# A change to a kernel

A Trainium2 kernel in Tile. Each change is traced through the code before it is run; then its result is given, and at the end why.

## The inputs

From the reference program:

~~~python
D_MODEL = 1024
BATCH = 1
SEQ = 1024
DEPTH = 2
CTX_LEN = 256
GRID_W = 64
D_GROUP = D_MODEL // 4
HG_HEADS = 4
HG_DK = D_GROUP // HG_HEADS
HG_DV = D_GROUP // HG_HEADS
HG_CHUNK = 16
RET_HEADS = 4
RET_DK = D_GROUP // RET_HEADS
RET_DV = D_GROUP // RET_HEADS
RET_CHUNK = 64
ROPE_BASE = 10000.0
GDN_HEADS = 4
GDN_DK = D_GROUP // GDN_HEADS
GDN_DV = D_GROUP // GDN_HEADS
GDN_CHUNK = 64
CONV_K = 3
S5_GROUP = 16
S5_GROUPS = D_GROUP // S5_GROUP
S5_STATE = 64
D_FF = 4 * D_MODEL
N_MOD = 6
EPS = 1e-6
LB_FLOOR = 1e-30
IN_SIZES = (D_GROUP, D_GROUP, D_GROUP, 2 * D_GROUP,
            D_GROUP, D_GROUP, D_GROUP, D_GROUP,
            3 * D_GROUP, D_GROUP, 2 * GDN_HEADS, 2 * GDN_HEADS,
            D_GROUP)
D_IN = sum(IN_SIZES)
kernel_name = 'hybrid_parallel_heads_dit_block'
F32 = jnp.float32
_first_inputs = setup_inputs
_narrow_inputs = setup_inputs
~~~

## The kernel

This version passes the check below. Parts that the changes do not touch are left out, as marked.

~~~python
import math
import numpy as np
import concourse.bass as bass
import concourse.tile as tile
from concourse import mybir
F32 = mybir.dt.float32
F32R = mybir.dt.float32r
AF = mybir.ActivationFunctionType
ALU = mybir.AluOpType
MULT, ADD, SUB = ALU.mult, ALU.add, ALU.subtract
L, D, T, TC, TL = 2, 1024, 1280, 256, 1024
EPS = 1e-6
def host_consts():
    f = np.float32
# ... lines 15 to 23 stand in the diff
    c['lmask'] = np.stack(lm, 1)
    rel = (np.arange(128)[None] - i[:, None]).astype(f)
    c['relp'] = np.stack([np.maximum(rel, 0), np.maximum(-rel, 0)], 1).astype(f)
    c['relm'] = np.stack([rel >= 0, rel <= 0], 1).astype(f)
    q = np.arange(128, dtype=f)
    c['qidx'] = np.broadcast_to(np.stack([q + 1, 128 - q])[None], (128, 2, 128)).astype(f).copy()
    c['kidx'] = np.stack([127 - q, q], 1).astype(f)
    half = 32
    inv = (10000.0 ** (-np.arange(half, dtype=np.float64) / half)).astype(f)
    ang = (np.arange(T, dtype=f)[:, None] * inv[None]).astype(np.float64)
    cos, sin = np.cos(ang).T, np.sin(ang).T
    c['rtab'] = np.stack([np.concatenate([cos, cos, cos, cos], 0), np.concatenate([-sin, sin, -sin, sin], 0)], 1)
    return {k: np.ascontiguousarray(v.astype(f)) for k, v in c.items()}
class K:
    pass
def bc(ap, shape):
    return ap.to_broadcast(shape)
def load_const(k, name):
    a = k.I[name]
    t = k.cpool.tile(list(a.shape), F32, name='c_' + name)
    k.nc.sync.dma_start(t, a)
    k.c[name] = t
    return t
def mx(k, name):
    tag, bufs = k.mxt
# ... lines 49 to 89 stand in the diff
    live = []
    for g in gens:
        live = [g] + live
        live = [x for x in live if next(x, live) is not live]
        yield
    while live:
        live = [x for x in live if next(x, live) is not live]
        yield
# ... lines 98 to 106 left out
Y2 = (slice(0, 64), slice(64, 128))
XY = ((0, 0), (1, 1), (0, 1), (1, 0))
def hgrn(k, l, need_ctx):
    nc = k.nc
    tp = k.tp
# ... lines 112 to 119 left out
    def products(key, query, other=0):
        z = QZ[zi[0] % 2]
        zi[0] += 1
        n, two, s = query.shape[1:]
        for y in range(2):
            nc.scalar.activation(z[Y2[y], y].rearrange('p (b two s) -> p b two s', two=two, s=s), query[Y2[y]], AF.Copy)
        ps = mx(k, 'hg_pa')
# ... lines 127 to 131 left out
        k.pace('hp', m)
        return ps.rearrange('p (b i) -> p b i', i=64)
    def stage1(sg):
        t0 = sg * 256
        full = need_ctx or sg > 0
        F = tp.tile([128, 2, 2, 256], F32, name='hg_f', tag='hg_f', bufs=1)
        nc.sync.dma_start(F.rearrange('p d k t -> p (d k) t'),
                          k.z[l][2:6, :, t0:t0 + 256].rearrange('k p t -> p k t'))
# ... lines 140 to 149 left out
        if full:
            q = tp.tile([128, 512], F32, name='hg_q', tag='hg_q', bufs=1)
            nc.sync.dma_start(q.rearrange('p (k t) -> p k t', k=2),
                              k.z[l][0:2, :, t0:t0 + 256].rearrange('k p t -> p k t'))
# ... lines 154 to 159 left out
            nc.vector.tensor_tensor(Q, bc(q[:, None, :], [128, 2, 512]), F.rearrange('p d k t -> p d (k t)'), op=MULT)
# ... lines 161 to 164 left out
            nc.vector.tensor_tensor(AD, ps, bc(k.c['dmask'][:, None, :], [128, 8, 64]), op=MULT)
        Tt = F.rearrange('p d k t -> p (d k t)')
        for li, s in enumerate((1, 2, 4, 8, 16, 32, 64)):
            nb = 256 // s
            if full:
                kp = tp.tile([128, 512], F32, name='hg_kp', tag='hg_kp', bufs=2)
                nc.scalar.activation(kp.rearrange('p (b two s) -> p b two s', two=2, s=s), pick(KK, s, 0, 512, 0), AF.Copy)
                ps = products(kp, pick(Q, s, 0, 512, 1), s // 64)
                if s < 64:
                    nc.vector.copy_predicated(AD, bc(k.c['lmask'].bitcast(mybir.dt.uint32)[:, li, None, :], [128, 8, 64]), ps)
                else:
                    for x in range(2):
                        nc.scalar.activation(A[Y2[x], :, 1 - x], ps[Y2[x]], AF.Copy)
# ... lines 178 to 180 left out
            t2 = Tt.rearrange('p (b two) -> p b two', two=2)
            nc.vector.tensor_tensor(Tn, t2[:, :, 0], t2[:, :, 1], op=MULT)
            kv4 = KK.rearrange('p d (b two s) -> p d b two s', two=2, s=s)
            sh = [128, nb, s]
            nc.gpsimd.tensor_tensor(kv4[:, 0, :, 0, :], kv4[:, 0, :, 0, :], bc(tv[:, 0, :, 1:2], sh), op=MULT)
            nc.gpsimd.tensor_tensor(kv4[:, 1, :, 1, :], kv4[:, 1, :, 1, :], bc(tv[:, 1, :, 0:1], sh), op=MULT)
            if full:
                qv4 = Q.rearrange('p d (b two s) -> p d b two s', two=2, s=s)
                nc.vector.tensor_tensor(qv4[:, 0, :, 1, :], qv4[:, 0, :, 1, :], bc(tv[:, 0, :, 0:1], sh), op=MULT)
                nc.vector.tensor_tensor(qv4[:, 1, :, 0, :], qv4[:, 1, :, 0, :], bc(tv[:, 1, :, 1:2], sh), op=MULT)
# ... lines 191 to 194 left out
        for c in range(2):
            ps = mx(k, 'hg_pt')
            for h2 in range(2):
                for d in range(2):
                    m = nc.tensor.transpose(ps[:, (h2 * 2 + d) * 128:(h2 * 2 + d) * 128 + 128],
                                            KK[:, d, h2 * 256 + c * 128:h2 * 256 + c * 128 + 128], k.c['ident'])
            k.pace('ht', m)
            kt = tp.tile([128, 2, 2, 2, 64], F32, name='hg_kt', tag='hg_kt', bufs=2)
            nc.scalar.activation(kt.rearrange('p k d y e -> p (k d y e)'), ps, AF.Copy)
            kts.append(kt)
        yield
        ps = mx(k, 'hg_pk')
# ... lines 207 to 214 left out
        k.pace('hk', m)
        nc.scalar.activation(SB[:, sg * 2:sg * 2 + 2].rearrange('p c k v -> p (c k v)'), ps[:, 256:512], AF.Copy)
# ... lines 217 to 229 left out
        ps = mx(k, 'hg_po')
# ... lines 231 to 242 left out
        k.pace('ho', m)
        OQ = OQs[sg] = tp.tile([128, 2, 2, 256], F32, name='hg_oq', tag='hg_oq', bufs=4)
        nc.scalar.activation(OQ[:, 0].rearrange('p k t -> p (k t)'), ps, AF.Copy)
        nc.vector.tensor_copy(OQ[:, 1].rearrange('p k t -> p (k t)'), Q[:, 1])
    def chain(c):
        p = bwd_next(c, 2, 10)
        if p is None:
            return
        for tl in range(2):
            nc.vector.scalar_tensor_tensor(SB[:, c, tl], SB[:, p, tl], CD[:, 1, tl, c:c + 1], SB[:, c, tl],
                                           op0=MULT, op1=ADD)
    def stage3(sg):
        O, Qb = OQs[sg][:, 0], OQs[sg][:, 1]
        ps = mx(k, 'hg_po').rearrange('p (k t) -> p k t', k=2)
# ... lines 257 to 262 left out
        k.pace('h3', m)
        nc.vector.tensor_tensor(O[:, :, :n * 128], O[:, :, :n * 128], ps[:, :, :n * 128], op=ADD)
        yield
        yield from gnorm(k, l, O, 6, sg, 256 * EPS, k.hgg[:, l:l + 1], 0)
# ... lines 267 to 271 left out
    for sg in range(1, 5):
# ... lines 273 to 275 left out
    yield from piped([stage3(sg) for sg in range(4, 0, -1)])
# ... lines 277 to 285 left out
    S = k.tp.tile([128, 10, 2, 2, 64], F32, name='rt_S', tag='rt_S')
# ... lines 287 to 320 left out
        kt = k.tp.tile([128, 2, 2, 256], F32, name='rt_kt', tag='rt_kt', bufs=1)
# ... lines 322 to 344 left out
        for tl in range(2):
# ... lines 346 to 386 left out
    yield from piped([stage1(sg) for sg in range(NS)])
    for c in range(9, 1, -1):
        chain(c, bwd_next(c, 2, 10), 1)
    yield from piped([stage2(sg) for sg in range(0 if need_ctx else 1, NS)])
def hg_params(k):
    nc = k.nc
    p = k.cpool
# ... lines 394 to 398 left out
    nc.vector.tensor_tensor(e, lg, bc(m[:, None, :], [128, 2, 4]), op=SUB)
# ... lines 400 to 402 left out
    nc.vector.tensor_tensor(e, e, bc(m[:, None, :], [128, 2, 4]), op=MULT)
# ... lines 404 to 416 left out
def ret_params(k):
    nc = k.nc
    p = k.cpool
# ... lines 420 to 431 left out
def ret_tables(k, l):
    nc = k.nc
    c = {}
    for n in ('relp', 'relm', 'qidx', 'kidx'):
        a = k.I[n]
        c[n] = k.tp.tile(list(a.shape), F32, name='c_' + n, tag=dict(relp='rt_xs', relm='rt_x', qidx='rt_x').get(n, 'rp_' + n),
# ... lines 438 to 444 left out
        for tl in range(2):
# ... lines 446 to 464 left out
def host_consts_gdn():
    f = np.float32
    c = {}
    k, p = np.arange(128)[:, None] % 64, np.arange(64)[None]
    c['gtri'] = np.stack([k <= p, k > p, k >= p, k < p, k >= 0 * p], 1).astype(f)
    j, i = np.arange(128)[:, None] % 64, np.arange(64)[None]
    c['gmask'] = np.stack([j <= i, j >= i], 1).astype(f)
    return {k: np.ascontiguousarray(v.astype(f)) for k, v in c.items()}
# ... lines 473 to 483 left out
def gdn_params(k):
    nc = k.nc
    p = k.cpool
# ... lines 487 to 497 left out
    k.gdg = p.tile([128, 2], F32, name='gdg5')
    nc.vector.tensor_scalar(k.gdg, t, 0.5, None, op0=MULT)
# ... lines 500 to 508 left out
def gdn_conv(k, l, need_ctx, kq, vp):
    nc = k.nc
    cv = lambda nm, i: (vp if i == 'v' else kq).tile([128, T], F32, name=nm, tag='gd_cv', bufs=3 if i == 'v' else k.ncv)
    gs = lambda nm, sh: k.gs.tile(sh, F32, name=nm, tag=nm, bufs=1)
    tk = lambda: kq.tile([128, 512], F32, name='gd_tk', tag='gd_tk', bufs=k.ntk)
    g = k.g
    row = {'q': 14, 'k': 16, 'v': 18}
    kv = k.kv[l]
    order = [(n, tl) for tl in range(2) for n in 'kq'] + [('v', 0), ('v', 1)]
    first = lambda nm: TC if nm == 'q' and not need_ctx else 0
    loaded = {}
    def load(i):
        if i < 6:
            nm, tl = order[i]
            t0 = first(nm)
            p, bufs = (vp, 1) if nm == 'v' else (kq, 2)
            x = loaded[nm, tl] = p.tile([128, T], F32, name='gd_xi', tag='gd_xi', bufs=bufs)
            nc.sync.dma_start(x[:, t0:], k.z[l][row[nm] + tl][:, t0:])
    load(0)
    def conv(nm, tl):
        t0 = first(nm)
# ... lines 530 to 533 left out
        nc.scalar.activation(y[:, t0:], x[:, t0:], AF.Copy, scale=w(1, 1))
        xl, yl = [t[:, TC:].rearrange('p (r w) -> p r w', w=64) for t in (x, y)]
        for a in range(3):
            for b in range(3):
# ... lines 538 to 543 left out
                if a == 1 and t0 == 0:
# ... lines 545 to 548 left out
        nc.scalar.activation(th[:, t0:], y[:, t0:], AF.Tanh, scale=0.5)
        nc.vector.scalar_tensor_tensor(y[:, t0:], th[:, t0:], 1.0, y[:, t0:], op0=ADD, op1=MULT)
        if nm != 'v':
            sq = cv('gd_x', nm)
            nc.scalar.activation(sq[:, t0:], y[:, t0:], AF.Square)
            nc.sync.dma_start(kv[t0 // 64:, :, 'kq'.index(nm) + 2, tl].rearrange('n p c -> p n c'),
                              y[:, t0:].rearrange('p (n c) -> p n c', c=64))
            return t0, y, sq
        return t0, y, None
    def tokens(nm, tl, y):
        t = cv('gd_x', nm)
        for c0 in (0, 4, 8):
            n = min(4, 10 - c0) * 128
            pt = mx(k, 'gd_pt')
            for c in range(0, n, 128):
                nc.tensor.transpose(pt[:, c:c + 128], y[:, c0 * 128 + c:c0 * 128 + c + 128], k.c['ident'])
            nc.scalar.activation(t[:, c0 * 128:c0 * 128 + n], pt[:, :n], AF.Copy)
        t = t.rearrange('p (n y c) -> p n y c', n=10, y=2)
# ... lines 567 to 575 stand in the diff
        for c in range(20):
            for r in Y2:
                nc.tensor.matmul(pk[r, c:c + 1], sq[r, c * 64:c * 64 + 64], k.c['gtri'][r, 4, 0:1], start=True, stop=True)
        nc.vector.tensor_scalar(ssk[:, tl], pk[:, 0:20], 4 * EPS, None, op0=ADD)
        nc.gpsimd.tensor_tensor(rk[:, tl], ssk[:, tl], k.mhalf[:, :20], op=ALU.pow)
# ... lines 581 to 592 stand in the diff
            na = 2 if c0 * 64 >= t0 else 1
            for i in range(4):
                c = slice((c0 + i) * 64, (c0 + i) * 64 + 64)
                for a in range(na):
                    for r in Y2:
                        nc.tensor.matmul(v[r, i, a], ky[r, c], (ky, qy)[a][r, c], start=True, stop=True)
            t = tk().rearrange('p (n a c) -> p n a c', n=4, a=2)
            nc.vector.tensor_tensor(t[:, :, 0], v[:, :, 0], bc(k.c['gtri'][:, None, 1], [128, 4, 64]), op=MULT)
            if na == 2:
                nc.scalar.activation(t[:, :, 1], v[:, :, 1], AF.Copy)
            for a in range(na):
                nc.sync.dma_start(k.kk[l][c0:c0 + 4, :, a, tl].rearrange('n p c -> p n c'), t[:, :, a])
        yield
    for tl in range(2):
# ... lines 607 to 609 left out
def gdn_stats(k, l):
    nc = k.nc
    g = k.g
    gs = lambda nm, sh: k.gs.tile(sh, F32, name=nm, tag=nm, bufs=1)
# ... lines 614 to 619 left out
    ST = gs('gd_st', [128, 4, 20, 2, 2])
    la, be, s1, s2 = (ST[:, i] for i in range(4))
    rk, ssk = g['rk'], g['ssk']
    rks = gs('gd_rks', [128, 20, 2, 2])
    ri = tmp('gd_ri', [128, 20, 2])
    def by_step(dst, src, d):
        if d == 0:
            nc.vector.tensor_copy(dst(slice(0, 20)), src(slice(0, 20)))
        else:
            for s in (slice(0, 4), slice(4, 20)):
                nc.vector.tensor_copy(dst(s), rev(src(s), 1))
    for d in range(2):
        by_step(lambda s: la[:, s, :, d], lambda s: AB[:, s, 0, :, d], d)
        by_step(lambda s: be[:, s, :, d], lambda s: AB[:, s, 1, :, d], d)
        by_step(lambda s: rks[:, s, :, d], lambda s: rk[:, :, s].rearrange('p h c -> p c h'), d)
    fl = lambda a: a.rearrange('p c h d -> p c (h d)')
    f2 = lambda a: a.rearrange('p c h d -> p (c h d)')
    nc.vector.tensor_tensor(fl(la), fl(la), bc(k.gdt[:, l, None, :], [128, 20, 4]), op=ADD)
# ... lines 638 to 642 left out
    nc.vector.tensor_tensor(fl(la), fl(la), bc(k.gna[:, l, None, :], [128, 20, 4]), op=MULT)
    nc.scalar.activation(f2(be), f2(be), AF.Tanh, scale=0.5)
    nc.vector.tensor_scalar(f2(be), f2(be), 0.5, 0.5, op0=MULT, op1=ADD)
    B2 = gs('gd_B2', [128, 20, 2, 2])
# ... lines 647 to 653 left out
    nc.vector.tensor_tensor(ri, rk.rearrange('p h c -> p c h'), ssk.rearrange('p h c -> p c h'), op=MULT)
    by_step(lambda s: s1[:, s, :, 1], lambda s: ri[:, s], 1)
    pg = mx(k, 'gd_g')
    pgv = pg[:, 0:320].rearrange('p (a c h d) -> p a c h d', a=4, c=20, h=2)
    for d in range(2):
        for a, m in enumerate(((0, 1, 4), (2, 3, 4))[d]):
            for r in Y2:
                nc.tensor.matmul(pgv[r, a, :, :, d], k.c['gtri'][r, m], la[r, :, :, d], start=True, stop=True)
    GE = gs('gd_ge3', [128, 3, 20, 2, 2])
    nc.scalar.activation(GE.rearrange('p a c h d -> p (a c h d)'), pg[:, 0:240], AF.Exp)
    Gp = gs('gd_gp', [128, 20, 2, 2])
    nc.vector.tensor_copy(f2(Gp), pg[:, 0:80])
    eg1 = gs('gd_eg1', [128, 20, 2, 2])
# ... lines 667 to 670 left out
    g.update(s1=s1, s2=s2, B2=B2, Gp=Gp, eg1=eg1, ekd=GE[:, 1], ctot=GE[:, 2])
def gdn_main(k, l, need_ctx, fp):
# ... lines 673 to 680 left out
    sc = lambda a, st: bc(a[:, st].rearrange('p h d -> p (h d)')[:, :, None], [128, 4, 64])
    Sst = []
    def front(b0):
        full = need_ctx or b0 >= 4
# ... lines 685 to 690 left out
        tiles = [(M, k.kk[l][:, :, 0])]
# ... lines 692 to 698 left out
        for d in range(2):
            E = early('gd_E', half, 2)
            ef = E.rearrange('p n h c -> p (n h c)')
            pG = mx(k, 'gd_pg')
            gp = bc(by_chunk(Gp, d)[:, :, :, None], half)
            nc.vector.tensor_tensor(E, bc(k.c['dmask'][:, None, None, :], half), gp, op=MULT)
            nc.tensor.matmul(pG, k.c['halves'], ef, start=True, stop=True)
# ... lines 706 to 713 left out
            nc.gpsimd.tensor_tensor(M[:, d], M[:, d], bc(by_chunk(B2, d)[:, :, :, None], half), op=MULT)
            if full:
                nc.vector.tensor_tensor(A[:, d], A[:, d], bc(k.c['gmask'][:, d, None, None], half), op=MULT)
# ... lines 717 to 719 left out
        blk = lambda y, b: (slice(64 * y + 32 * b, 64 * y + 32 * b + 32), slice(32 * b, 32 * b + 32), (2 * y + b) * 16)
# ... lines 721 to 729 left out
        for j in range(1, 31):
            sh = [nl, 31 - j, j]
            u = tmp[:nl, :(31 - j) * j].rearrange('p (r c) -> p r c', c=j)
            eng.tensor_tensor(u, bc(TL[:nl, j + 1:, j:j + 1], sh), bc(TL[:nl, j:j + 1, :j], sh), op=MULT)
# ... lines 734 to 751 left out
    def back(w):
        M, TT, XX = w['M'], w['TT'], w['XX']
        Yn = k.tp.tile([128, 2, BS, 2, 32], F32, name='gd_Yn', tag='gd_Yn', bufs=1)
        pY = mx(k, 'gd_py')
        v = pY.rearrange('p (d s h c) -> p d s h c', s=4, h=2, d=2)
        for s in range(BS):
            for h2 in range(2):
                for d in range(2):
                    for y in range(2):
                        lo, hi = slice(64 * y, 64 * y + 32), slice(64 * y + 32, 64 * y + 64)
                        rhs = TT[hi, 0, s, h2, 32:64] if d == 0 else XX[hi, s, h2]
                        nc.tensor.matmul(v[lo, d, s, h2], M[hi, d, s, h2, 0:32], rhs, start=True, stop=True)
        for y in range(2):
            lo = slice(64 * y, 64 * y + 32)
            nc.scalar.activation(Yn[lo].rearrange('p d s h c -> p (d s h c)'), pY[lo], AF.Copy)
        pZ = mx(k, 'gd_pz')
        v = pZ.rearrange('p (d s h c) -> p d s h c', s=4, h=2, d=2)
        for s in range(BS):
            for h2 in range(2):
                for d in range(2):
                    for y in range(2):
                        lo, hi = slice(64 * y, 64 * y + 32), slice(64 * y + 32, 64 * y + 64)
# ... lines 774 to 778 left out
        for y in range(2):
            lo, hi = slice(64 * y, 64 * y + 32), slice(64 * y + 32, 64 * y + 64)
            nc.scalar.activation(TT[lo, 0, :, :, 32:64], v[lo, 0], AF.Copy)
            nc.scalar.activation(TT[hi, 1, :, :, 0:32], v[hi, 1], AF.Copy)
    def step(st, i, w):
        full = need_ctx or st >= 4
        TT = w['TT']
        at = (i, BS - 1 - i)
# ... lines 787 to 791 left out
        s3 = lambda a: bc(a[:, st][:, :, :, None], [128, 2, 2, 64])
        S = Sst[-1] if st else None
# ... lines 794 to 798 left out
        if st:
# ... lines 800 to 804 left out
            k.pace('g1', m)
# ... lines 806 to 812 left out
        p2 = mc(k, 'gd_p2')
        u = p2[:, 0:256].rearrange('p (h d c) -> p h d c', h=2, d=2)
# ... lines 815 to 818 left out
        k.pace('g2', m)
# ... lines 820 to 823 left out
        if st < 19:
            v3 = p2[:, 256:512].rearrange('p (h d c) -> p h d c', h=2, d=2)
# ... lines 826 to 829 left out
            k.pace('g3', m)
# ... lines 831 to 838 left out
        if full:
# ... lines 840 to 849 left out
            k.pace('go', m)
            OE = tile_('gd_OE', [128, 2, 2, 64], 2)
            nc.scalar.activation(OE.rearrange('p h d c -> p (h d c)'), po[:, 0:256], AF.Copy)
            for d in range(2):
                c0 = chunk_of(st, d) * 64
                nc.sync.dma_start(k.og[l][d, :, :, c0:c0 + 64].rearrange('h p c -> p h c'), OE[:, :, d])
# ... lines 856 to 864 left out
            with k.tc.high_priority(offset=k.chainprio):
                step(b * BS + i, i, fr[b])
            yield
def gdn_out(k, l, need_ctx):
    nc = k.nc
    def out(sg):
        o = [k.tp.tile([128, 2, 256], F32, name='gd_o', tag='rt_x', bufs=3) for d in range(2)]
# ... lines 872 to 878 stand in the diff
    g = lambda n: np.asarray(inp[n])
    dup = lambda a: np.concatenate([a, a], 0)
    gp = lambda a: dup(a.transpose(3, 0, 1, 2))
    dt = np.broadcast_to(g('s5_log_dt')[..., None], (2, 2, 16, 64))
    o['s5base'] = np.stack([gp(g('s5_lam_re')), gp(g('s5_lam_im')), gp(dt)], 1)
    b = [dup(g(n).transpose(2, 0, 1, 3)) for n in ('s5_b_re', 's5_b_im')]
    c = [dup(g(n).transpose(3, 0, 1, 2)) for n in ('s5_c_re', 's5_c_im')]
# ... lines 886 to 889 left out
def s5_params(k):
    nc = k.nc
    p = k.cpool
# ... lines 893 to 900 left out
        return k.tp.tile([128, 64], F32, name=f'sb{n_[0]}', tag=f'sb{n_[0]}', bufs=1)
# ... lines 902 to 929 left out
    C3 = float(2 * np.pi - C1 - C2)
# ... lines 931 to 937 left out
        sg = 1.0 if i % 4 == 1 else -1.0
# ... lines 939 to 967 left out
    for n in (1, 2, 4):
        sh = [128, 64, n]
        ar, ai = bc(PR[:, :, n:n + 1], sh), bc(PI[:, :, n:n + 1], sh)
# ... lines 971 to 978 left out
    for i, (t, b, sg) in enumerate(((PR, PI, 1.0), (PI, PR, -1.0))):
# ... lines 980 to 1014 left out
    k.s5.update(d=dg[:, 0], hb=hb)
# ... lines 1016 to 1021 left out
def s5_tables(k, l):
# ... lines 1023 to 1026 left out
    for qi in range(4):
        q4 = slice(4 * qi, 4 * qi + 4)
# ... lines 1029 to 1045 left out
        for d in range(2):
            f_r, f_i = bc(fr[:, d, :, None], sh), bc(fi[:, d, :, None], sh)
# ... lines 1048 to 1067 left out
                nc.tensor.transpose(ps[:, g * 128:g * 128 + 128], ee[:, g].rearrange('p s c -> p (s c)'), k.c['ident'])
# ... lines 1069 to 1123 left out
def s5(k, l, need_ctx):
    nc = k.nc
    tp = k.tp
# ... lines 1127 to 1138 left out
        for (t0, nn, n0) in ((0, 32, 0), (TC, 128, 32)):
# ... lines 1140 to 1144 left out
                    m = nc.tensor.transpose(ps[:nn, si * 128:si * 128 + 128], src, k.c['ident'])
# ... lines 1146 to 1156 left out
    def quarter(qi):
        tl, hq = qi // 2, qi % 2
# ... lines 1159 to 1169 left out
        for d in range(2):
# ... lines 1171 to 1186 left out
            t1, t2 = (tile_('s5_t1', [128, 2, NB], 's5_t1', 3) for _ in range(2))
# ... lines 1188 to 1190 left out
            V.tensor_tensor(t2, pp[0], sn, op=MULT)
            V.tensor_tensor(xr, xr, t1, op=ADD)
            G.tensor_tensor(xi, xi, t2, op=SUB)
            for ri in range(2):
                for g in range(2):
                    x = XX[ri][:, g]
                    V.tensor_tensor_scan(x, bc(r8[:, d, g:g + 1], [128, NB]), x, 0.0, op0=MULT, op1=ADD)
            cs, sn = PC[:, d, :, :N1], PS[:, d, :, :N1]
            xr, xi = (XX[ri][:, :, :N1] for ri in range(2))
            t1, t2 = (tile_('s5_t3', [128, 2, NB], 's5_t1', 3)[:, :, :N1] for _ in range(2))
            G.tensor_tensor(t1, xi, sn, op=MULT)
            G.tensor_tensor(t2, xr, sn, op=MULT)
# ... lines 1203 to 1206 left out
            cuts = ((slice(0, N1), slice(1, NB)),) if d == 0 else ((slice(0, 31), slice(0, 31)), (slice(31, N1), slice(32, NB)))
            for y in range(2):
                for a, b in cuts:
                    o = [H[r, y::2, b] if d == 0 else rev(H[r, y::2, b], 2) for r in Y2]
                    V.tensor_tensor(o[0], xr[Y2[y], :, a], t1[Y2[y], :, a], op=SUB)
                    V.scalar_tensor_tensor(o[1], xi[Y2[y], :, a], -1.0, t2[Y2[y], :, a], op0=MULT, op1=SUB)
        if hq == 0:
            YYs[tl] = tile_('s5_yy', [128, 8, NB])
        for g2 in range(2):
            ps = mx(k, 's5_py')
# ... lines 1217 to 1223 left out
            k.pace('sy', m)
            g0 = 4 * hq + 2 * g2
            nc.scalar.activation(YYs[tl][:, g0:g0 + 2, lo:],
                                 ps[:, 0:2 * NB].rearrange('p (g n) -> p g n', g=2)[:, :, lo:], AF.Copy)
# ... lines 1228 to 1230 left out
    def finish(tl):
        YY = YYs[tl]
        for (t0, nn, n0) in segs:
            W = W_()
            for g4 in range(2):
                ps = mx(k, 's5_pw')
                for g in range(4):
                    m = nc.tensor.transpose(ps[:nn, g * 128:g * 128 + 128], YY[:, g4 * 4 + g, n0:n0 + nn], k.c['ident'])
                k.pace('sw', m)
                nc.scalar.activation(rev(W[:nn, :, g4 * 4:g4 * 4 + 4, :], 1).rearrange('p t g c -> p g t c'),
                                     ps[:nn].rearrange('p (g t c) -> p g t c', g=4, t=8), AF.Copy)
            for t4 in range(2):
                ps = mx(k, 's5_pu')
                for t in range(4):
                    m = nc.tensor.transpose(ps[:, t * nn:t * nn + nn], W[:nn, t4 * 4 + t].rearrange('p g c -> p (g c)'),
                                            k.c['ident'][:nn, :nn])
                k.pace('su', m)
                vw = lambda a: a[:, tl, t0:t0 + 8 * nn].rearrange('p (n t) -> p t n', t=8)[:, t4 * 4:t4 * 4 + 4]
                V.scalar_tensor_tensor(vw(XG), vw(UT), s['d'][:, l, tl:tl + 1],
                                       ps[:, 0:4 * nn].rearrange('p (t n) -> p t n', t=4), op0=MULT, op1=ADD)
    blocks = ([(0, 256)] if need_ctx else []) + [(256, 512), (768, 512)]
    def gelu(tl):
        for (b0, bn) in blocks:
            x = XG[:, tl, b0:b0 + bn]
            a = tile_('s5_th', [128, 512], bufs=3)[:, :bn]
            nc.scalar.activation(a, x, AF.Square)
# ... lines 1257 to 1260 left out
    yield from piped([quarter(qi) for qi in range(4)])
    GW = tile_('s5_gw', [128, 2, 256], 's5_h', 2)
    nc.sync.dma_start(GW, k.I['s5glu'][:, l])
    for m in range(2):
        for (b0, bn) in blocks:
            ps = mx(k, 's5_pg')
# ... lines 1267 to 1269 left out
            k.pace('sg', mm)
# ... lines 1271 to 1288 left out
    tl = lambda a: a.reshape(2, 8, 128, -1).transpose(0, 2, 1, 3)
# ... lines 1290 to 1300 left out
def split_st(k, st, shape):
    nc = k.nc
    hi = k.wp.tile(shape, F32R, name='w_hi', tag='w_hi', bufs=k.wb[1])
    lo = k.wp.tile(shape, F32R, name='w_lo', tag='w_lo', bufs=k.wb[1])
    fl = lambda a: a.rearrange({2: 'p a -> p a', 3: 'p a b -> p (a b)', 4: 'p a b c -> p (a b c)'}[len(shape)])
    nc.scalar.activation(fl(hi), fl(st), AF.Copy)
# ... lines 1307 to 1310 left out
def split_w(k, src, shape):
    st = k.wp.tile(shape, F32, name='w_st', tag='w_st', bufs=k.wb[0])
    k.nc.sync.dma_start(st, src)
    return split_st(k, st, shape)
# ... lines 1315 to 1327 left out
def modulation(k, l, r, mp, wtag, tag='mo'):
# ... lines 1329 to 1332 left out
    for kt in range(8):
        for j in range(4):
# ... lines 1335 to 1337 left out
            nc.tensor.matmul(ps[32 * j:32 * j + 2], k.csil[:, kt], w[:, (j % q) * 512:(j % q) * 512 + 512],
                             start=(kt == 0), stop=(kt == 7), tile_position=(0, 32 * j))
# ... lines 1340 to 1345 left out
    for q in range(4):
        nc.tensor.transpose(pt[:, q * 128:q * 128 + 128], MR[:, q * 128:q * 128 + 128], k.c['ident'])
# ... lines 1348 to 1357 left out
def square(k, acc, x, kt, b0, bn):
    nc = k.nc
    a = acc[:, b0:b0 + bn]
    if kt == 0:
        nc.scalar.activation(a, x, AF.Square)
        return
    sq = k.np_.tile([128, 512], F32, name='nr_sq', tag='t2', bufs=k.nt2)[:, :bn]
    nc.scalar.activation(sq, x, AF.Square)
    eng = nc.gpsimd if kt in k.sqp else nc.vector
# ... lines 1367 to 1383 stand in the diff
    s = 1 if b0 == 0 else 0
    sl = slice(b0, b0 + bn)
    rb = rnorm(k, acc, b0, bn)
    for kt in range(8):
        hi, lo = H[kt]
        u = k.np_.tile([128, 512], F32, name='nm_u', tag='t2', bufs=k.nt2)[:, :bn]
        nc.vector.tensor_tensor(u, X(kt)[:, sl], rb[:, :bn], op=MULT)
        a = k.mod[l][:, s, (part + 1) * 8 + kt:(part + 1) * 8 + kt + 1]
        b = k.mod[l][:, s, part * 8 + kt:part * 8 + kt + 1]
        if kt in k.nva:
# ... lines 1394 to 1396 left out
        nc.scalar.activation(hi[:, sl], u, AF.Copy)
        eng = nc.gpsimd if kt in k.nlp else nc.vector
        eng.tensor_tensor(lo[:, sl], u, hi[:, sl].bitcast(F32), op=SUB)
def evict(k, out, ps):
# ... lines 1401 to 1403 left out
    else:
        k.nc.scalar.activation(out, ps, AF.Copy)
def proj_steps(k, l, H, rows, need_ctx):
    nc = k.nc
    def weights(row):
        if row in ('h', 'r'):
# ... lines 1410 to 1415 left out
        for kt in range(8):
# ... lines 1417 to 1428 left out
    def outs(row):
# ... lines 1430 to 1433 left out
        return [(b0, bn, bn, k.z[l][row, :, b0:b0 + bn]) for b0, bn in (ALL if need_ctx or row in CTX_ROWS else LAT)]
    if rows[0] == k.rowsA[0] and 'h' not in rows[:2]:
        W = [weights(r) for r in rows[:2]]
        for b in ALL:
            for r, w in zip(rows[:2], W):
                for o in outs(r):
                    if b[0] <= o[0] < b[0] + b[1]:
                        yield from product(r, w, *o)
        k.rows_done.update(rows[:2])
        rows = rows[2:]
    for r in rows:
        w = weights(r)
        for o in outs(r):
            yield from product(r, w, *o)
        k.rows_done.add(r)
def pace(k, i, m):
    with k.tc.issue_after(m.ins), k.tc.high_priority(offset=-k.lowprio):
        for _ in range(k.npace.get(i, 0)):
            next(k.filler, None)
# ... lines 1453 to 1464 left out
        k.tp, k.mxt = tp, (tag, k.nps[tag])
# ... lines 1466 to 1480 left out
def load_a(k, l, kts, pool, nt, blocks, pair):
# ... lines 1482 to 1484 left out
    for kt, (b0, bn) in [(kt, b) for b in blocks for kt in kts] if few else [(kt, b) for kt in kts for b in blocks]:
        sc = 0.25 if kt >= 6 else 1.0
        if True:
            at = pool.tile([128, 512], F32, name='at', tag='t2', bufs=nt)
            sl = slice(b0, b0 + bn)
            nc.sync.dma_start(at[:, :bn], k.a[l][kt, :, sl])
            nc.scalar.activation(A[kt][0][:, sl], at[:, :bn], AF.Copy, scale=sc)
# ... lines 1492 to 1494 left out
def w_out(k, l, A, blocks, start, done, few=False):
# ... lines 1496 to 1498 left out
    def weights(m):
        for c in [[i for i in kts if i // 4 == j] for j in sorted({i // 4 for i in kts})]:
            hi, lo = split_w(k, k.I['w_o'][l, m, :, c[0]:c[-1] + 1], [128, len(c), 128])
            W.update({(m, kt): (hi[:, j], lo[:, j]) for j, kt in enumerate(c)})
    def product(m, b0, bn):
# ... lines 1504 to 1506 left out
        sl = slice(b0, b0 + bn)
        yield from mm3(k, ps[:, :bn], [W[m, kt] + (A[kt][0][:, sl], A[kt][1][:, sl]) for kt in kts])
# ... lines 1509 to 1511 left out
    if few:
        a, n = kts[0], len(kts)
        for m in range(0, 8, 2):
# ... lines 1515 to 1518 left out
            W.update({(m + i, a + j): (hi[:, i, j], lo[:, i, j]) for i in range(2) for j in range(n)})
        for b0, bn in blocks:
            for m in range(8):
                yield from product(m, b0, bn)
        return
    for m in range(8):
        weights(m)
        for b0, bn in blocks:
            yield from product(m, b0, bn)
def mlp(k, l, H, X, blocks, final):
# ... lines 1529 to 1532 left out
    def up(W, hid, b0, bn):
        hi, lo = hid
        sl = slice(b0, b0 + bn)
# ... lines 1536 to 1538 left out
        r = k.xp.tile([128, 512], F32, name='up_r', tag='t2', bufs=k.nt2)
        q = k.xp.tile([128, 512], F32, name='up_q', tag='t2', bufs=k.nt2)
        nc.scalar.activation(r[:, :bn], ps[:, :bn], AF.Relu)
        nc.gpsimd.tensor_tensor(q[:, :bn], r[:, :bn], r[:, :bn], op=MULT)
        nc.scalar.activation(hi[:, sl], q[:, :bn], AF.Copy)
# ... lines 1544 to 1546 left out
    def down(hs, ws, m, b0, bn):
        s = 1 if b0 == 0 else 0
        sl = slice(b0, b0 + bn)
        ps = mmt(k, 'dn_ps')
        c = slice((m % 4) * 128, (m % 4) * 128 + 128)
# ... lines 1552 to 1556 left out
    for f in range(0, 32, 2):
# ... lines 1558 to 1569 left out
        if prev is not None:
# ... lines 1571 to 1583 left out
def program(k):
    from contextlib import ExitStack
    nc, tc = k.nc, k.tc
    with ExitStack() as es:
        pool = lambda st, name, **kw: st.enter_context(tc.tile_pool(name=name, bufs=1, **kw))
        near = lambda st, name, **kw: pool(st, name, reuse_waits='tile', **kw)
        k.cpool = pool(es, 'c')
        k.dp = pool(es, 'dp', space=bass.MemoryType.DRAM)
        k.psum = pool(es, 'ps', space=bass.MemoryType.PSUM)
        k.sp, k.gs = pool(es, 'sp'), pool(es, 'gs')
# ... lines 1594 to 1599 stand in the diff
        k.kk, k.og, k.kv = dt('kk', [20, 128, 2, 2, 64]), dt('og', [2, 2, 128, T]), dt('kv', [20, 128, 4, 2, 64])
        xs = dt('xs', [8, 128, T])[0]
        k.lanes = [k.dp.tile([3, 64, 32, 32], F32, name=f'lanes{i}') for i in range(10)]
        k.toep = [k.dp.tile([2, 16, 2, 240], F32, name=f'toep{i}') for i in range(8)]
        k.pace = lambda i, m: pace(k, i, m)
        k.rows_done = set()
        k.filler = iter(())
        k.li = k.ti = k.wc = k.ec = k.mi = 0
        k.mml = DENSE
        k.vecs = k.cpool.tile([128, 136], F32, name='vecs')
        nc.sync.dma_start(k.vecs, k.I['vecs'])
# ... lines 1611 to 1619 stand in the diff
        nc.vector.scalar_tensor_tensor(k.csil, k.csil, 1.0, cc, op0=ADD, op1=MULT)
        nc.vector.tensor_scalar(k.csil.rearrange('p a b -> p (a b)'), k.csil.rearrange('p a b -> p (a b)'), 0.5, None, op0=MULT)
        k.mod = {l: k.cpool.tile([128, 2, 48], F32, name=f'mod{l}') for l in range(2)}
        hs = ExitStack()
        k.wp = near(es, 'wp', side='right')
        with ExitStack() as st:
            k.np_ = pool(st, 'n0')
            xt = [k.np_.tile([128, T], F32, name=f'x0{i}') for i in range(8)]
            acc = k.np_.tile([128, T], F32, name='nr_acc')
            for kt in range(8):
                nc.sync.dma_start(xt[kt], k.I['xT'][kt])
            run(modulation(k, 0, 0, k.np_, ('w_mo', 6, 2)))
            for kt in range(8):
                for b in ALL:
                    square(k, acc, xt[kt][:, b[0]:b[0] + b[1]], kt, *b)
            with ExitStack() as st2:
                k.tp = near(st2, 'su', side='right')
                gdn_params(k)
                s5_params(k)
            k.hp = near(hs, 'hp', side='right')
# ... lines 1640 to 1646 stand in the diff
            need = l == 0
            blocks = ALL if need else LAT
            xsrc = k.I['xT'] if l == 0 else xs
            k.mml = ('mm',)
            k.g = {}
            k.rows_done.clear()
            k.wpool, k.ecm = k.balance[0]
            k.filler = proj_steps(k, l, H, k.rowsA, need)
# ... lines 1655 to 1658 left out
            with ExitStack() as st:
                gv, gc, su, tb = (near(st, f'{n}{l}') for n in ('gv', 'gc', 'su', 'tb'))
                with hi():
                    for i, _ in enumerate(within(k, gdn_conv(k, l, need, gc, gv), su, 'mx')):
# ... lines 1663 to 1668 left out
            with ExitStack() as st, hi():
                gs, fp = near(st, f'gs{l}'), near(st, f'gf{l}')
                run(within(k, gdn_main(k, l, need, fp), gs, 'mx'))
            finish_rows(k, [0, 1, 2, 3, 4, 5, 6, 7, 'h'])
            with ExitStack() as st, hi():
                run(within(k, hgrn(k, l, need), near(st, f'hg{l}'), 'mx'))
# ... lines 1675 to 1677 left out
            with ExitStack() as st:
                s5p, wa = near(st, f's5{l}'), near(st, 'wa')
                rtp = near(st, f'rt{l}', side='right')
                def first():
                    pair = lambda: [wa.tile([128, T], F32R, name=n, tag='h', bufs=4) for n in ('ahi', 'alo')]
                    def start(m, b0, bn):
                        x = wa.tile([128, 512], F32, name='xp', tag='t2', bufs=k.nwa)[:, :bn]
                        nc.sync.dma_start(x, xsrc[m, :, b0:b0 + bn])
                        return x
                    yield from w_out(k, l, load_a(k, l, (0, 1), wa, k.nwa, blocks, pair), blocks, start,
                                     lambda m, b0, bn, x: nc.sync.dma_start(xs[m, :, b0:b0 + bn], x))
                k.filler = first()
                with hi():
                    out = within(k, gdn_out(k, l, need), rtp, 'mx')
                    a, b = within(k, s5(k, l, need), s5p, 'mc'), within(k, ret(k, l, need), rtp, 'mx')
# ... lines 1693 to 1709 left out
            with ExitStack() as st:
                k.xp = k.np_ = near(st, f'ml{l}')
                t0 = blocks[0][0]
                pair = lambda: [k.xp.tile([128, T], F32R, name=n, tag='hid', bufs=k.nhid) for n in ('ahi', 'alo')]
                A = load_a(k, l, (6, 7), k.xp, k.nt2, blocks, pair)
                new_acc = lambda: k.xp.tile([128, T], F32, name='nr_acc', tag='hid', bufs=k.nhid)
                acc = [new_acc()]
                H = [hpair(k) for _ in range(8)]
                def done(m, b0, bn, x):
                    square(k, acc[0], x, m, b0, bn)
                    if m == 7:
                        norm_mod(k, X, acc[0], l, 3, b0, bn, H)
# ... lines 1722 to 1726 left out
                def final(m, b0, bn):
                    k.mml = DENSE
                    if (m, b0) == (0, t0):
                        acc[0] = new_acc()
                    sl = slice(b0, b0 + bn)
                    if m is not None:
                        square(k, acc[0], Xt[m][:, sl], m, b0, bn)
                        return
                    if l == 0:
                        norm_mod(k, X, acc[0], 1, 0, b0, bn, H2)
                        return
                    rb = rnorm(k, acc[0], b0, bn)
                    for kt in range(8):
                        u = k.np_.tile([128, 512], F32, name='nm_u', tag='t2', bufs=k.nt2)
                        nc.vector.scalar_tensor_tensor(u, Xt[kt][:, sl], k.vecs[:, 128 + kt:129 + kt], rb,
# ... lines 1742 to 1750 left out
DENSE = ('mm', 'mx', 'mc', 'mo', 'mm', 'mx', 'mc', 'mx')
DENSE2 = ('mm', 'mx', 'mc', 'mm', 'mx', 'mc', 'mx')
def tune(k):
    k.nps = dict(mm=2, mx=3, mc=2, mo=1)
# ... lines 1755 to 1766 left out
    k.npace = dict(g1=5, g2=4, g3=2, go=2, hp=8, ht=4, hk=4, ho=4, h3=4, gn=4, rt=4, rk=4, ra=4, ro=4, sw=4, su=4, sx=6, sy=6, sg=4)
# ... lines 1768 to 1770 left out
    k.nt2 = 5
# ... lines 1772 to 1777 left out
def host_inputs(inputs):
    o = {}
    for f in (host_consts, host_consts_gdn):
        o.update(f())
    for f in (host_params, host_params_gdn, host_params_s5, host_dense):
        o.update(f(inputs))
    return o
def kernel(**inputs):
    import concourse.bacc as _bacc
    from concourse.bass_utils import run_bass_kernel_spmd as _run
    nc = _bacc.Bacc("TRN2", target_bir_lowering=False, num_devices=1)
    arrays, k = {}, K()
    k.I, k.c = {}, {}
    for name, a in host_inputs(inputs).items():
        arrays['in_' + name] = a
        k.I[name] = nc.dram_tensor('in_' + name, a.shape, F32, kind="ExternalInput").ap()
# ... lines 1794 to 1800 left out
    return np.ascontiguousarray(out.reshape(D, TL).T)[None]
~~~

## The check

Each version is built for the chip and then run in the instruction-level simulator with its race detector on. The run must end, and the outputs must be finite and agree with the reference within bounds. A version can fail by a data race, a semaphore race, a deadlock, NaN or inf, wrong values, a read of memory that it has not written, or a refusal by the build. The simulator fills memory that was never written with NaN and refuses most reads of bytes that still belong to an earlier tile. Tile gives a tile its slot at its first write; tiles of one tag take their slots in the order in which the code first writes them, while other ready work may be reordered; a deadlock over slots is found when the kernel is built. The race detector takes semaphore waits and drains, with what follows from them, as order. Queue order serves between TensorE's matmuls and transposes, except in the row-tile case below; on another engine it does not order a compute instruction's write after an earlier compute instruction's read, whatever the distance. It also counts as data races, when nothing orders them, two engines on one PSUM bank and 32-partition quadrant, reads included; two matmuls from different row tiles of one tiling mode into one bank and quadrant; and two Pool instructions in which different Q7 cores both read or both write the same 16 partitions, the cores being counted from each operand's start partition. A wait on an engine's compute instruction covers its earlier compute instructions. Most reads of SBUF or PSUM bytes last written under another tensor's name are refused, padding included.

## Change 1, to the kernel above

~~~diff
--- before.py
+++ after.py
@@ -15,9 +15,9 @@
     c = {}
     i = np.arange(128)
     c['ident'] = np.eye(128, dtype=f)
-    c['sel8'] = (np.arange(8)[:, None, None] == np.arange(4)[None, :, None] * 2 + (i // 64)[None, None, :]).astype(f)
+    c['sel'] = (i[:, None] % 32 == i[None] // 64).astype(f)
+    c['heads'] = (i[:, None] // 64 == np.arange(32)[None] % 2).astype(f)
     c['halves'] = (i[:, None] // 64 == i[None] // 64).astype(f)
-    c['hmask'] = (i[:, None] // 64 == np.arange(2)[None]).astype(f)
     p, j = i[:, None] % 64, np.arange(64)[None]
     c['dmask'] = (p == j).astype(f)
     lm = [((p // (2 * s) == j // (2 * s)) & (p // s != j // s)).astype(f) for s in (1, 2, 4, 8, 16, 32)]
@@ -49,41 +49,43 @@
     return k.psum.tile([128, 512], F32, name=name, tag=tag, bufs=bufs)
 def mc(k, name):
     return k.psum.tile([128, 512], F32, name=name, tag='mc', bufs=k.nmc)
-def gnorm(k, l, o, gtile, seg, eps, gv, kt, eq=None):
+def sums(k, p, weight, x):
+    for i in range(x.shape[1] // 128):
+        m = k.nc.tensor.matmul(p[32 * i:32 * i + 32, :128], weight, x[:, i * 128:i * 128 + 128], start=True, stop=True,
+                               tile_position=(0, 32 * i))
+    return m
+def spread(k, p, r, n):
+    for i in range(n):
+        q = slice(32 * i, 32 * i + 32)
+        m = k.nc.tensor.matmul(p[:, i * 128:i * 128 + 128], k.c['sel'][q], r[q], start=True, stop=True)
+    return m
+def gnorm(k, l, o, gtile, seg, eps, gv, kt):
     nc = k.nc
     t0 = seg * 256
     tp = k.tp
     gate = tp.tile([128, 2, 256], F32, name='gn_gate', tag='gn_gate', bufs=2)
     nc.sync.dma_start(gate, k.z[l][gtile:gtile + 2, :, t0:t0 + 256].rearrange('k p t -> p k t'))
-    sq = tp.tile([128, 2, 256], F32, name='gn_sq', tag='gn_sq', bufs=1)
-    nc.scalar.activation(sq, o, AF.Square)
+    if eps is None:
+        eq = tp.tile([128, 128], F32, name='gn_eq', tag='gn_eq', bufs=2)
+        nc.sync.dma_start(eq, k.eq[l][seg])
+    sq = tp.tile([128, 512], F32, name='gn_sq', tag='gn_sq', bufs=1)
+    nc.scalar.activation(sq.rearrange('p (k t) -> p k t', k=2), o, AF.Square)
     p2 = mx(k, 'gn_ss')
-    for pr in range(2):
-        for tl in range(2):
-            m = nc.tensor.matmul(p2[:, pr * 4 + tl * 2:pr * 4 + tl * 2 + 2], sq[:, tl, pr * 128:pr * 128 + 128],
-                                 k.c['hmask'], start=True, stop=True)
-    k.pace('gn', m)
-    ms = tp.tile([128, 8], F32, name='gn_ms', tag='gn_ms', bufs=2)
-    if eq is None:
-        nc.vector.tensor_scalar(ms, p2[:, :8], 1.0 / 64, float(eps), op0=MULT, op1=ADD)
+    k.pace('gn', sums(k, p2, k.c['heads'], sq))
+    ms = tp.tile([128, 128], F32, name='gn_ms', tag='gn_ms', bufs=1)
+    if eps is None:
+        nc.vector.scalar_tensor_tensor(ms, p2[:, :128], 1.0 / 64, eq, op0=MULT, op1=ADD)
     else:
-        nc.vector.scalar_tensor_tensor(ms, p2[:, :8], 1.0 / 64, eq[:, seg * 2:seg * 2 + 2].rearrange('p c h -> p (c h)'),
-                                       op0=MULT, op1=ADD)
-    r = tp.tile([128, 8], F32, name='gn_r', tag='gn_r', bufs=2)
-    nc.gpsimd.tensor_tensor(r, ms, k.mhalf[:, :8], op=ALU.pow)
+        nc.vector.tensor_scalar(ms, p2[:, :128], 1.0 / 64, float(eps), op0=MULT, op1=ADD)
+    r = tp.tile([128, 128], F32, name='gn_r', tag='gn_r', bufs=1)
+    nc.gpsimd.tensor_tensor(r, ms, bc(k.mhalf[:, :1], [128, 128]), op=ALU.pow)
     th = tp.tile([128, 2, 256], F32, name='gn_th', tag='gn_sq', bufs=1)
     nc.scalar.activation(th, gate, AF.Tanh, scale=0.5)
     nc.vector.scalar_tensor_tensor(gate, th, 1.0, gate, op0=ADD, op1=MULT)
     yield
-    nc.tensor.transpose(p2[:8, 128:256], r, k.c['ident'])
-    rt = tp.tile([8, 128], F32, name='gn_rt', tag='gn_rt', bufs=2)
-    nc.scalar.activation(rt, p2[:8, 128:256], AF.Copy)
-    p3 = mx(k, 'gn_rb').rearrange('p (k t) -> p k t', k=2)
-    for pr in range(2):
-        for tl in range(2):
-            m = nc.tensor.matmul(p3[:, tl, pr * 128:pr * 128 + 128], k.c['sel8'][:, pr * 2 + tl], rt, start=True, stop=True)
-    k.pace('gn', m)
-    nc.vector.tensor_tensor(o, o, p3, op=MULT)
+    p3 = mx(k, 'gn_rb')
+    k.pace('gn', spread(k, p3, r, 4))
+    nc.vector.tensor_tensor(o, o, p3.rearrange('p (k t) -> p k t', k=2), op=MULT)
     nc.vector.scalar_tensor_tensor(o, o, 0.5 if gv is None else gv, gate, op0=MULT, op1=MULT)
     nc.sync.dma_start(k.a[l][kt:kt + 2, :, t0:t0 + 256].rearrange('k p t -> p k t'), o)
 def piped(gens):
@@ -567,9 +569,8 @@
         for x, p in enumerate(Y2):
             for y, r in enumerate(Y2):
                 nc.sync.dma_start(kv[x::2, r, 'kv'.index(nm), tl].rearrange('n p c -> p n c'), t[p, :, y])
-    ssk, eq = gs('gd_ssk', [128, 2, 20]), gs('gd_eq', [128, 10, 4])
-    rk = gs('gd_rk', [128, 2, 20])
-    g.update(ssk=ssk, eq=eq, rk=rk)
+    ssk, rk = gs('gd_ssk', [128, 2, 20]), gs('gd_rk', [128, 2, 20])
+    g.update(ssk=ssk, rk=rk)
     for tl in range(2):
         _, ky, sq = conv('k', tl)
         pk = mx(k, 'gd_ss')
@@ -581,12 +582,18 @@
         tokens('k', tl, ky)
         yield
         t0, qy, sq = conv('q', tl)
-        c0 = t0 // 128
-        pk = mx(k, 'gd_ss')
-        for c in range(c0, 10):
-            nc.tensor.matmul(pk[:, c * 2:c * 2 + 2], sq[:, c * 128:c * 128 + 128], k.c['hmask'], start=True, stop=True)
-        nc.vector.tensor_scalar(eq[:, c0:, 2 * tl:2 * tl + 2], pk[:, c0 * 2:20].rearrange('p (c h) -> p c h', h=2),
-                                4 * EPS, 64 * EPS, op0=ADD, op1=MULT)
+        for s0, n in ((0, 4), (4, 1)) if need_ctx else ((1, 4),):
+            pk = mx(k, 'gd_ss')
+            q2 = slice(64 * tl, 64 * tl + 64)
+            for hf in range(2):
+                q = slice(64 * tl + 32 * hf, 64 * tl + 32 * hf + 32)
+                nc.tensor.matmul(pk[q, :n * 128], k.c['heads'],
+                                 sq[:, s0 * 256:(s0 + n) * 256].rearrange('p (n h t) -> p n h t', n=n, h=2)[:, :, hf],
+                                 start=True, stop=True, tile_position=(0, q.start))
+            eq = tk()
+            nc.vector.tensor_scalar(eq[q2, :n * 128], pk[q2, :n * 128], 4 * EPS, 64 * EPS, op0=ADD, op1=MULT)
+            nc.sync.dma_start(k.eq[l][s0:s0 + n, q2].rearrange('n p t -> p n t'),
+                              eq[q2, :n * 128].rearrange('p (n t) -> p n t', n=n))
         for c0 in range(0, 20, 4):
             ps = mx(k, 'gd_kk')
             v = ps.rearrange('p (n a c) -> p n a c', n=4, a=2)
@@ -872,7 +879,7 @@
         for d in range(2):
             nc.sync.dma_start(o[d], k.og[l][d, :, :, sg * 256:sg * 256 + 256].rearrange('h p t -> p h t'))
         nc.vector.tensor_tensor(o[0], o[0], o[1], op=ADD)
-        yield from gnorm(k, l, o[0], 20, sg, None, k.gdg[:, l:l + 1], 4, eq=k.g['eq'])
+        yield from gnorm(k, l, o[0], 20, sg, None, k.gdg[:, l:l + 1], 4)
     yield from piped([out(sg) for sg in range(0 if need_ctx else 1, 5)])
 def host_params_s5(inp):
     o = {}
@@ -1367,17 +1374,15 @@
     eng.tensor_tensor(a, a, sq, op=ADD)
 def rnorm(k, acc, b0, bn):
     nc = k.nc
+    n = bn // 128
     p = mmt(k, 'nr_ps')
-    n = bn // 128
-    for i in range(n):
-        nc.tensor.matmul(p[:, i:i + 1], acc[:, b0 + i * 128:b0 + i * 128 + 128], k.c['ones'], start=True, stop=True)
-    ms = k.np_.tile([128, 4], F32, name='nr_ms', tag='nr_ms', bufs=2)
-    nc.vector.tensor_scalar(ms[:, :n], p[:, :n], 1.0 / D, EPS, op0=MULT, op1=ADD)
-    r = k.np_.tile([128, 4], F32, name='nr_r', tag='nr_r', bufs=2)
-    nc.gpsimd.tensor_tensor(r[:, :n], ms[:, :n], k.mhalf[:, :n], op=ALU.pow)
+    sums(k, p, k.c['ones'], acc[:, b0:b0 + bn])
+    q = slice(0, 32 * n)
+    ms = k.np_.tile([128, 128], F32, name='nr_ms', tag='nr_ms', bufs=1)
+    nc.vector.tensor_scalar(ms[q], p[q, :128], 1.0 / D, EPS, op0=MULT, op1=ADD)
+    nc.gpsimd.tensor_tensor(ms[q], ms[q], bc(k.mhalf[q, :1], [32 * n, 128]), op=ALU.pow)
     rb = mmt(k, 'nr_rb')
-    for i in range(n):
-        nc.tensor.transpose(rb[:, i * 128:i * 128 + 128], bc(r[:, i:i + 1], [128, 128]), k.c['ident'])
+    spread(k, rb, ms, n)
     return rb
 def norm_mod(k, X, acc, l, part, b0, bn, H):
     nc = k.nc
@@ -1594,6 +1599,7 @@
         dt = lambda n, sh: {l: k.dp.tile(sh, F32, name=f'{n}{l}') for l in range(2)}
         k.z, k.zh, k.zr = dt('z', [24, 128, T]), dt('zh', [10, 128, 272]), dt('zr', [10, 128, 256])
         k.a = dt('a', [8, 128, T])
+        k.eq = dt('eq', [5, 128, 128])
         k.kr = dt('kr', [5, 128, 512])
         k.s5t = dt('s5t', [4, 128, TBO[-1]])
         k.s5x = k.dp.tile([128, 2, 64, 9], F32, name='s5x')
@@ -1611,9 +1617,10 @@
         cc = k.cpool.tile([128, 8, 2], F32, name='cc')
         nc.sync.dma_start(cc, k.I['cc'])
         load_const(k, 'ident')
+        load_const(k, 'sel')
         k.mhalf = k.cpool.tile([128, 20], F32, name='mhalf')
         nc.vector.memset(k.mhalf, -0.5)
-        k.c['ones'] = k.cpool.tile([128, 1], F32, name='ones1')
+        k.c['ones'] = k.cpool.tile([128, 32], F32, name='ones')
         nc.vector.memset(k.c['ones'], 1.0)
         k.csil = k.cpool.tile([128, 8, 2], F32, name='csil')
         nc.scalar.activation(k.csil, cc, AF.Tanh, scale=0.5)
@@ -1640,7 +1647,7 @@
             H = [hpair(k) for _ in range(8)]
             for b in ALL:
                 norm_mod(k, lambda kt: xt[kt], acc, 0, 0, *b, H)
-        for n in ('hmask', 'halves', 'gtri', 'gmask', 'sel8', 'dmask', 'lmask'):
+        for n in ('halves', 'gtri', 'gmask', 'heads', 'dmask', 'lmask'):
             load_const(k, n)
         hi = lambda: tc.high_priority(offset=k.hiprio)
         for l in range(2):
~~~

### Trace

1. Hunks in order.
- Constants: `sel8` and `hmask` go. `sel` [128,128] and `heads` [128,32] come in.
- New `sums` (column-tiled matmuls into one PSUM tile) and `spread` (partition-sliced matmuls into one PSUM tile). `gnorm` uses both; `gn_ms` and `gn_r` grow to [128,128] with bufs=1; `gn_eq` is loaded from DRAM; the transpose and `gn_rt` go.
- `gdn_conv`: the SBUF tile `gd_eq` goes.
- `gdn_conv`, q branch: sums through `heads` into `mx` tiles, evacuated to a `gd_tk` tile, then a DMA to `k.eq[l]`.
- `gdn_out`: the `eq` argument goes.
- `rnorm`: `sums`, an in-place pow on `nr_ms` [128,128] bufs=1, then `spread` into `nr_rb`.
- New DRAM tile `eq` [5,128,128].
- `sel` is loaded early; `ones` becomes [128,32].
- The late constant list takes `heads`.

2. Are the new names written before their first read? `load_const(k, 'sel')` stands beside `ident`, ahead of the first `norm_mod`. `ones` is memset whole by `nc.vector.memset(k.c['ones'], 1.0)`. `heads` loads before `for l in range(2)`, and its readers (`gdn_conv`, `gnorm`) are inside that loop. No printed line still names `hmask`, `sel8` or `k.g['eq']`. All three constants are ready in time.

3. `sums` in `rnorm`. The first caller is `for b in ALL: norm_mod(...)`. The definition of `ALL` is left out. `s = 1 if b0 == 0 else 0` and the s5 list `[(0, 256)] + [(256, 512), (768, 512)]` point to bn = 256 and 512, so n = 2 or 4. For bn = 512:
- i=0 writes `p[0:32, :128]`, position (0,0).
- i=1 writes `p[32:64]`, position (0,32).
- i=3 writes `p[96:128]`, position (0,96).

lhsT is `ones` [128,32] and rhs is [128,128], so K=128, M=32, N=128. The column position equals the output's start partition. All four share one row tile and write different quadrants. Each `start=True` clears bits only in its own quadrant, and nothing accumulates. No conflict arises here.

4. The evacuation. `q = slice(0, 32 * n)`, so `p[q, :128]` covers exactly the quadrants that step 3 wrote. The pow runs on GpSimd with SBUF operands `ms[q]` and `k.mhalf[q, :1]`, all starting at partition 0. PSUM is not touched by it, and each Q7 core keeps to its own 16 partitions. With bufs=1, the next `nr_ms` waits for the `spread` matmuls that read the current one. Those need only `rb` from `mmt`, whose lines are left out.

5. Values of `spread`. `sel[i, j] = (i % 32 == j // 64)`. Within a 32-row block, row 0 selects columns 0 to 63 and row 1 selects columns 64 to 127. The other 30 rows are zero. So `out[j, t] = r[32*i + j//64, t]`. In `rnorm` every row of the block holds the same sum. The 30 unused rows are finite, because the sum plus EPS is positive, so no zero times inf occurs. The arithmetic is right.

6. Which array tiles does `spread` use, and where do they write? The lines are `q = slice(32 * i, 32 * i + 32)` and `matmul(p[:, i * 128:i * 128 + 128], k.c['sel'][q], r[q], start=True, stop=True)`. K=32, M=128, N=128.
- i=0: operands at partitions 0 to 31, row tile 0, output bytes 0 to 511 on all 128 partitions.
- i=1: partitions 32 to 63, row tile 32, bytes 512 to 1023.
- i=2: row tile 64, bytes 1024 to 1535.
- i=3: row tile 96, bytes 1536 to 2047.

The Trainium skill, "TensorE: Matmul & The Clock Gate", says the row position follows where lhsT and rhs start in SBUF, and that matmuls in distinct row groups run concurrently. `p` is one tile. In `gnorm` it is `mx`, [128,512] fp32, 2048 bytes a partition, which is one bank. In `rnorm` up to 512 columns of `rb` are written, again one bank's worth. Every matmul writes all four quadrants of that bank.

7. Does anything order trip 0 against trip 1? Both are TensorE instructions with disjoint output columns, so no data dependence joins them. Both wait on the same producer, the pow into `ms`, and that wait does not separate them. `spread` contains no wait, drain or separate tile per trip. Two TensorE instructions under Tile have queue order only, and the check does not accept queue order across row tiles. The Trainium skill, "PSUM — Partial Sum Buffer", states that different row tiles cannot use one bank at the same time, that software must synchronise them, and that such writes raise the collision error from four fp32 columns upward. Here there are 128 columns. All trips have the same 32-row by 128-column mode. This meets the check's rule exactly: different row tiles, one tiling mode, one bank and quadrant. It arises already at n = 2.

8. Do the kernel's existing row-tiled matmuls differ from this? `matmul(pk[r, c:c + 1], sq[r, ...], k.c['gtri'][r, 4, 0:1])` with `r in Y2` sends row tile 0 to partitions 0 to 63 and row tile 64 to partitions 64 to 127. In `back`, `hi` = 32:64 writes `lo` = 0:32 and `hi` = 96:128 writes 64:96. Their quadrants are disjoint, whereas `spread` overlaps in all four. The removed code also stayed in one row tile: full 128-row transposes in `rnorm`, and `rt` at partitions 0 to 7 in `gnorm`.

9. Could the build stop first? The i=3 trip starts its operands at partition 96 with no `tile_position`, whereas `sums` and `modulation` pass one for their column tiles. The TensorE page lists 0, 32, 64 and 96 as positions. How the builder derives the position is not in the printed lines, so a refusal is possible but not shown. Space growth is small: 512 bytes for `sel`, about 1.9 KiB in `gnorm` pools, about 0.5 KiB in `rnorm`. The totals cannot be formed.

10. The `eq` path. For tl=0, hf = 0 and 1 write partitions 0:32 and 32:64; for tl=1, 64:96 and 96:128. K=128, N = n·128 ≤ 512. With `need_ctx`, (0,4) covers columns 0:1024 and (4,1) covers 1024:1280, so segments 0 to 4. Without it, (1,4) covers 256:1280, matching t0 = 256 and readers `range(1, 5)`. In `gnorm`, `sq` block i = 2·tl + half lands on quadrant i, and `eq` uses partition 64·tl + 32·hf, the same quadrant. `tensor_scalar` reads only `pk[q2]`, which is written. Both halves of each `k.eq` segment are stored before `gdn_out` reads it. Layout and coverage agree.

11. `gnorm` slots under `piped`. The list puts the new generator first, so segment 2's first half is traced before segment 1's second half. The second `gn_r` (bufs=1) needs segment 1's `spread` to finish. That needs `p3` from `mx`. Each `p2` is now released once `ms` is computed, and the second `gn_ms` waits only for the first pow, so `mx` slots free up. No cycle shows in the printed lines, provided Tile reorders ready work.

12. Weighing. Values, coverage and first writes hold (steps 2 to 5, 10). A build refusal over the partition-96 row tile, space or slots is possible but unsupported by printed lines (steps 9, 11). The bank conflict in `spread` follows from the code on every schedule and is met in the first `rnorm`, before any mixer runs. The forecast is a data race between the row-tile matmuls writing the `nr_rb` bank.

Verdict before the run: it fails with a data race (chance of passing: 7 in 100).

### Result

The version failed with a data race.

~~~text
PsumBankConflict: PSUM bank conflict (core 0): PE WRITE(nr_rb_564) and the earlier PE WRITE(nr_rb_564) both use PSUM bank 4, partitions 0-31, and nothing orders them: the earlier instruction is PE instruction #31 and engine PE is only synchronized with PE instructions through #18. PSUM collision: two Tensor Engine matmuls from different row tiles (stationary operands at SBUF partitions 0 and 32, tiling mode 32x128) write the same PSUM bank quadrant (partitions 0-127 and 0-127) without ordering. The PE array runs different row tiles of one tiling mode concurrently; on trn2 this is NRT error 1004 (PSUM_COLLISION) at 4 or more fp32 columns per matmul and silently wrong sums at 1-2 columns.
Prior Instruction I-565 :  PE Matmult wait:S[Pool_49]>=8 out=[dt.float32@nr_rb_564_set:[[512, 128], [1, 128]]] in=[dt.float32@nr_ms_561_set:[[128, 32], [1, 128]], dt.float32@c_sel_116_set:[[128, 32], [1, 128]]] start_tensor_calc=True stop_tensor_calc=True tile_size=(32, 128) tile_position=(0, 0) 
Current Instruction I-566 :  PE Matmult out=[dt.float32@nr_rb_564_set+128:[[512, 128], [1, 128]]] in=[dt.float32@nr_ms_561_set+4096:[[128, 32], [1, 128]], dt.float32@c_sel_116_set+4096:[[128, 32], [1, 128]]] start_tensor_calc=True stop_tensor_calc=True tile_size=(32, 128) tile_position=(32, 0)  update:S[PE_49]+=6
~~~

## Trying a fix

Steps 6 and 7 found it: `PE WRITE(nr_rb_564)` by I-565 and I-566 is `spread` with i = 0 and 1, row tiles 0 and 32 in mode 32x128, both on bank 4, with PE synchronized only through #18. The repair must give all `spread` matmuls one row tile; its sole printed definition also serves `gnorm`.

~~~diff
--- before.py
+++ after.py
@@ -16,5 +16,5 @@
     i = np.arange(128)
     c['ident'] = np.eye(128, dtype=f)
-    c['sel'] = (i[:, None] % 32 == i[None] // 64).astype(f)
+    c['sel'] = (i[:, None, None] == np.arange(4)[None, :, None] * 32 + (i // 64)[None, None, :]).astype(f)
     c['heads'] = (i[:, None] // 64 == np.arange(32)[None] % 2).astype(f)
     c['halves'] = (i[:, None] // 64 == i[None] // 64).astype(f)
@@ -57,6 +57,5 @@
 def spread(k, p, r, n):
     for i in range(n):
-        q = slice(32 * i, 32 * i + 32)
-        m = k.nc.tensor.matmul(p[:, i * 128:i * 128 + 128], k.c['sel'][q], r[q], start=True, stop=True)
+        m = k.nc.tensor.matmul(p[:, i * 128:i * 128 + 128], k.c['sel'][:32 * n, i], r[:32 * n], start=True, stop=True)
     return m
 def gnorm(k, l, o, gtile, seg, eps, gv, kt):
~~~

Every `spread` matmul now starts at partition 0 with 64 or 128 rows, so one row tile writes the bank in queue order. Column j of `sel[:, i]` picks row 32*i + j//64; all other rows enter as zero times a finite, written value. `sel` grows from 512 to 2048 bytes a partition, what the removed `sel8` reserved, so space is a small risk. The new `eq` path has not yet been simulated and could hide a second fault. Chance of passing: 85 in 100.

The patched version was refused by the build.

~~~text
ValueError: Not enough space for pool "ml0" with 44.5 kb per partition, max_allocated=0 in MemoryType.SB. There was 44.375 kb per partition left
  Pool allocated at kernel.py:1592
  line 1804, in kernel: program(k)
  line 1591, in program: with ExitStack() as es:
~~~

### A second try, on top of the first

The first try's cause stands: the build ended before the simulator could test the row tiles. Its patch fell short on space. The message asks 44.5 kb for `ml0` and finds 44.375 kb, 0.125 kb short. The patch grew `sel` in the lasting pool `k.cpool` from 128 to 512 columns, 512 to 2048 bytes, or 1.5 kb a partition; the failing version, without that growth, was built and simulated. The slip was to count only the removed `sel8` against it and not the widened `heads`, `ones`, `gn_ms`, `gn_r` and `nr_ms`. This repair gives one row tile without a larger constant. Column 32*i + h of `ident` is exactly the selector for half h, broadcast over 64 stationary columns. It is already loaded, so `sel` can go, which frees space in every phase instead of in `ml0` alone.

~~~diff
--- before.py
+++ after.py
@@ -16,5 +16,4 @@
     i = np.arange(128)
     c['ident'] = np.eye(128, dtype=f)
-    c['sel'] = (i[:, None, None] == np.arange(4)[None, :, None] * 32 + (i // 64)[None, None, :]).astype(f)
     c['heads'] = (i[:, None] // 64 == np.arange(32)[None] % 2).astype(f)
     c['halves'] = (i[:, None] // 64 == i[None] // 64).astype(f)
@@ -57,5 +56,8 @@
 def spread(k, p, r, n):
     for i in range(n):
-        m = k.nc.tensor.matmul(p[:, i * 128:i * 128 + 128], k.c['sel'][:32 * n, i], r[:32 * n], start=True, stop=True)
+        for h in range(2):
+            m = k.nc.tensor.matmul(p[64 * h:64 * h + 64, i * 128:i * 128 + 128],
+                                   bc(k.c['ident'][:32 * n, 32 * i + h:32 * i + h + 1], [32 * n, 64]), r[:32 * n],
+                                   start=True, stop=True, tile_position=(0, 64 * h))
     return m
 def gnorm(k, l, o, gtile, seg, eps, gv, kt):
@@ -1617,5 +1619,4 @@
         nc.sync.dma_start(cc, k.I['cc'])
         load_const(k, 'ident')
-        load_const(k, 'sel')
         k.mhalf = k.cpool.tile([128, 20], F32, name='mhalf')
         nc.vector.memset(k.mhalf, -0.5)
~~~

Space falls 512 bytes below the version that already built. All matmuls of one `spread` use row position 0 with 32*n rows; halves h = 0 and 1 are column tiles on disjoint quadrants, so queue order serves. Each output row still gets row 32*i + h, with zeros times finite written values. The new risk is a step-0 stationary operand, though the old `rnorm` broadcast the input of a transpose likewise. The unsimulated `eq` path may still hide a fault. Chance of passing: 83 in 100.

The patched version passed the check.

The run confirms that one row tile per `spread` passes, as do the step-0 stationary operand and the `eq` path; it was not run on a chip. The patch cures the fault. It gives up the constant `sel` and the row tiles' overlap, and issues 2n matmuls for n. "The repair must give all `spread` matmuls one row tile" is too strong: separate PSUM tiles or a wait would serve too. The second try's list of what the first left out is also wrong in part: `gn_ms` and `gn_r` stand in pools that close before `ml0` opens, so they take nothing from it; `heads` and `ones` in `k.cpool` and `nr_ms` in `ml0` itself do count.

## Why change 1 failed

The deciding rule is in the Trainium skill, "PSUM — Partial Sum Buffer": different row tiles must not write one bank and quadrant at once, and software must order them. At this width a chip would report the collision too (not run). Before the change, full 128-row transposes and one operand at partitions 0 to 7 stayed in a single row tile, where queue order serves.

The trace in hindsight. Step 7 decided it, on the tiles and byte ranges of step 6. Two figures in step 9 are false. The growth of about 1.9 KiB in the `gnorm` pools leaves out the removed `gn_rt` (two slots of 512 bytes a partition), so before padding it is about 0.9 KiB where `gn_eq` is used. The 512 bytes given there as growth for `sel` likewise leave out the removed `sel8`, 2048 bytes a partition, so the constants shrink. Neither bore on the verdict.

The result settles step 9 in part: the version built, and the position was derived from the operands' start partition. The run stopped at the pair 0 and 32, before the trip at partition 96, and the patched version has no such trip. Space was closer than step 9 suggests: the first try's 1.5 kb more was refused. Step 11's slot doubt is settled, as the build found no cycle. Steps 3, 4 and 6 rested on left-out `ALL` and `mmt`; the message confirms rows of 512 elements for `nr_rb`. Step 10's `eq` path stands unchanged in the patched version, which passed.

To carry over. When a change slices matmul operands at different start partitions (0, 32, 64, 96) in a loop, list the bank and quadrants that each trip writes. Two row tiles of one tiling mode on one bank and quadrant need a wait or an explicit drain between them, or else separate PSUM tiles, outputs in different quadrants, or operands that all start at the same partition.
